# A change to a kernel

A Trainium2 kernel in Tile. Each change is traced through the code before it is run; then its result is given, and at the end why.

## The inputs

From the reference program:

~~~python
D_MODEL = 2048
BATCH = 1
SEQ = 256
DEPTH = 2
GRID_W = 64
HEAD_DIM = 128
N_HEADS = 16
N_KV = 4
GROUP = N_HEADS // N_KV
Q_WIDTH = N_HEADS * HEAD_DIM
KV_WIDTH = N_KV * HEAD_DIM
AXIS_DIM = HEAD_DIM // 2
ROPE_THETA = 10000.0
Q_BLOCK = 128
N_FOURIER_GROUPS = 4
FOURIER_GROUP_DIM = 256
F_WIDTH = N_FOURIER_GROUPS * FOURIER_GROUP_DIM
IN_WIDTH = Q_WIDTH + 2 * KV_WIDTH + F_WIDTH
N_BRANCHES = 2
MEM_TOKENS = 256
X_HEADS = 4
X_HEAD_DIM = 128
X_WIDTH = X_HEADS * X_HEAD_DIM
D_FF = 5632
CONV_WIDTH = 3
EPS = 1e-6
kernel_name = "hybrid_gqa_fourier_memxattn_convffn_encoder"
_drawn_inputs = setup_inputs
def setup_inputs(seed: int = 0) -> dict:
    key = jax.random.key(seed)
    ks = jax.random.split(key, 24)
    L = DEPTH
    def dense(k, shape, fan_in):
        return jax.random.normal(k, shape, jnp.float32) * (fan_in ** -0.5)
    def gain(k, shape):
        return 1.0 + 0.02 * jax.random.normal(k, shape, jnp.float32)
    return {
        'x': jax.random.normal(ks[0], (BATCH, SEQ, D_MODEL), jnp.float32),
        'mem': jax.random.normal(ks[1], (BATCH, MEM_TOKENS, D_MODEL), jnp.float32),
        'mix_pre_g': gain(ks[2], (L, D_MODEL)),
        'w_in': dense(ks[3], (L, D_MODEL, IN_WIDTH), D_MODEL),
        'q_norm_g': gain(ks[4], (L, HEAD_DIM)),
        'k_norm_g': gain(ks[5], (L, HEAD_DIM)),
        'w_attn_o': dense(ks[6], (L, Q_WIDTH, D_MODEL), Q_WIDTH),
        'w_four_o': dense(ks[7], (L, F_WIDTH, D_MODEL), F_WIDTH),
        'w_gate': dense(ks[8], (L, D_MODEL, N_BRANCHES * D_MODEL), D_MODEL),
        'b_gate': 0.01 * jax.random.normal(ks[9], (L, N_BRANCHES * D_MODEL), jnp.float32),
        'w_mix_o': dense(ks[10], (L, D_MODEL, D_MODEL), D_MODEL),
        'mix_post_g': gain(ks[11], (L, D_MODEL)),
        'xa_pre_g': gain(ks[12], (L, D_MODEL)),
        'mem_norm_g': gain(ks[13], (L, D_MODEL)),
        'w_xq': dense(ks[14], (L, D_MODEL, X_WIDTH), D_MODEL),
        'w_xkv': dense(ks[15], (L, D_MODEL, 2 * X_WIDTH), D_MODEL),
        'w_xo': dense(ks[16], (L, X_WIDTH, D_MODEL), X_WIDTH),
        'xa_post_g': gain(ks[17], (L, D_MODEL)),
        'ffn_pre_g': gain(ks[18], (L, D_MODEL)),
        'w_up': dense(ks[19], (L, D_MODEL, 2 * D_FF), D_MODEL),
        'conv_w': dense(ks[20], (L, CONV_WIDTH, 2 * D_FF), CONV_WIDTH),
        'conv_b': 0.01 * jax.random.normal(ks[21], (L, 2 * D_FF), jnp.float32),
        'w_down': dense(ks[22], (L, D_FF, D_MODEL), D_FF),
        'ffn_post_g': gain(ks[23], (L, D_MODEL)),
    }
def setup_inputs(seed=0):
    import zlib
    import numpy as np
    out = dict(_drawn_inputs(seed))
    spreads = {}
    factors = {'q_norm_g': 8.0,
     'k_norm_g': 8.0,
     'b_gate': 8.0,
     'mix_post_g': 2.939,
     'xa_pre_g': 3.614,
     'xa_post_g': 3.38,
     'ffn_pre_g': 2.933,
     'conv_b': 6.088,
     'ffn_post_g': 4.243}
    for name, (base, spread) in spreads.items():
        noise = np.random.default_rng([zlib.crc32(name.encode()), seed]).standard_normal(out[name].shape)
        drawn = base * np.exp(spread * noise) if base else spread * noise
        out[name] = __import__('jax').numpy.asarray(drawn.astype(out[name].dtype))
    for name, factor in factors.items():
        out[name] = (out[name] * factor).astype(out[name].dtype)
    return out
~~~

## The kernel

This version passes the check below. Parts that the changes do not touch are left out, as marked.

~~~python
from contextlib import ExitStack
from itertools import chain
import numpy as np
import concourse.bass as bass
import concourse.tile as tile
from concourse import mybir
from concourse._compat import with_exitstack
F32 = mybir.dt.float32
F32R = mybir.dt.float32r
AF = mybir.ActivationFunctionType
ALU = mybir.AluOpType
AX = mybir.AxisListType
PSUM = bass.MemoryType.PSUM
P = 128
D = 2048
T = 256
L = 2
KT = D // P
# ... lines 19 to 21 left out
DFF = 5632
NQ = 4
QK = DFF // P // NQ
EPS = 1e-6
UW = 2048
HW = 1024
EARLY = 2
O_MIXPRE, O_MIXPOST, O_XAPRE, O_MEMG, O_XAPOST, O_FFNPRE, O_FFNPOST = range(0, 112, 16)
O_BG, O_CW0, O_CW1, O_CW2, O_CB, O_QG, O_KG, NPAR = 112, 144, 232, 320, 408, 496, 497, 498
C_ID, C_COS, C_SIN, NCON = 0, 128, 384, 640
C_T1, C_CC, C_SC, NDFT = 0, 512, 1024, 1536
@with_exitstack
def encoder(ctx: ExitStack, tc: tile.TileContext, t, out):
    nc = tc.nc
    def pool(name, bufs=1, **kw):
        return ctx.enter_context(tc.tile_pool(name=name, bufs=bufs, **kw))
    cp = pool("const")
# ... lines 39 to 45 stand in the diff
    ps_pt = pool("ps_pt", 1, space=PSUM)
    ps_pv = pool("ps_pv", 1, space=PSUM)
    ones = cp.tile([P, P], F32, tag="ones", name="ones")
    nc.vector.memset(ones, 1.0)
    sides = cp.tile([P, 2], F32, tag="sides", name="sides")
    nc.vector.memset(sides, 0.0)
    for a in range(2):
        nc.vector.memset(sides[a * 64 : (a + 1) * 64, a : a + 1], 1.0)
    eps_t = cp.tile([P, 1], F32, tag="eps", name="eps_t")
    nc.vector.memset(eps_t, EPS)
    zero_t = cp.tile([P, 2], F32, tag="zero", name="zero_t")
    nc.vector.memset(zero_t, 0.0)
    con = cp.tile([P, NCON], F32, tag="con", name="con")
    ident = con[:, C_ID : C_ID + P]
    cos_t = con[:, C_COS : C_COS + T]
# ... lines 61 to 69 stand in the diff
        return t2.tile([P, 2, T], dt, tag="t2", name=name)
    def psum(name):
        return ps_mm.tile([P, 512], F32, tag="mm", name=name)
    def psum_pv(name):
        return ps_pv.tile([P, 512], F32, tag="pv", name=name)
# ... lines 75 to 81 stand in the diff
        def __init__(self, src, n=UW, cuts=None):
            self.cuts = cuts or [(c, min(HW, n - c)) for c in range(0, n, HW)]
            self.loaded = [load(src[:, c : c + m], m) for c, m in self.cuts]
            self.parts = []
        def split(self, pieces=2):
            i = len(self.parts)
# ... lines 88 to 94 stand in the diff
            i = max(i for i, (c, _) in enumerate(self.cuts) if c <= col)
            hi, lo = self.parts[i]
            c = col - self.cuts[i][0]
            return hi[:, c : c + width], lo[:, c : c + width]
    def unit(src, n=UW):
        w = Unit(src, n)
        w.split()
        return w
    def block(ps, w, col, a, first, last):
        hi, lo = w(col)
        nc.tensor.matmul(ps, hi, a, start=first, stop=False, skip_group_check=True)
        nc.tensor.matmul(ps[:, :T], lo, a[:, 0:T], start=False, stop=last, skip_group_check=True)
    def block_merged(ps, w, col, a, first, last):
        hi, lo = w(col)
        for i, (x, y) in enumerate(((hi, a[:, :T]), (hi, a[:, T:]), (lo, a[:, :T]))):
            nc.tensor.matmul(ps[:, :T], x, y, start=first and i == 0, stop=last and i == 2)
    def flat(a, kt):
        return a[:, kt].rearrange("p s n -> p (s n)")
    def ws_chunk(src, A, nkt, name="ws", blk=block, between=None):
        w = unit(src, nkt * P)
        ps = psum(name)
        for k in range(nkt):
            blk(ps, w, k * P, flat(A, k), k == 0, k == nkt - 1)
            if k == 8 and between is not None:
                between()
        return ps
    def ko_ws(src, A, dst):
        w = Unit(src[0])
        w.split(1)
        yield
        w.split()
        yield
        pss = [psum(f"ko{j}") for j in range(4)]
        for g in range(4):
            ahead = unit(src[g + 1]) if g < 3 else None
            yield
            for k in range(4):
                kt = 4 * g + k
                for j in range(4):
                    block_merged(pss[j], w, k * 512 + j * P, flat(A, kt), kt == 0, kt == KT - 1)
            w = ahead
            if g == 3:
                for j in range(4):
                    nc.scalar.copy(dst[j], pss[j][:, :T])
            yield
    def ko_as(src, A, pss, w0=None):
# ... lines 141 to 146 left out
        for g in range(4):
            ahead = unit(src[g + 1]) if g < 3 else None
            yield
            for k in range(4):
                kt = 4 * g + k
                hi, lo = w(k * 512, 512)
                for j in range(2):
                    ah = A[:, kt, 0, j * P : (j + 1) * P]
                    al = A[:, kt, 1, j * P : (j + 1) * P]
# ... lines 156 to 160 left out
    def run(gen):
        for _ in gen:
            pass
    def merge(ps, dst):
        b = tmp1("half")
        nc.scalar.copy(b, ps[:, T : 2 * T])
        nc.vector.tensor_add(dst, ps[:, :T], b)
    def split(src, dst):
        nc.scalar.copy(dst[:, 0], src)
        nc.vector.tensor_sub(dst[:, 1], src, dst[:, 0].bitcast(F32))
    def scaled_split(src, gain, dst):
        hi, lo = dst if isinstance(dst, list) else (dst[:, 0], dst[:, 1])
        nc.scalar.activation(hi, src, AF.Copy, scale=gain)
        return nc.vector.scalar_tensor_tensor(
            out=lo, in0=src, scalar=gain, in1=hi.bitcast(F32), op0=ALU.mult, op1=ALU.subtract
# ... lines 176 to 182 stand in the diff
            self.waiting = []
        def add(self, src):
            pair = len(src.shape) == 3
            if self.n < 2 and not (self.n and pair):
                sq = self.acc if pair else self.acc[:, self.n]
            else:
                sq = tmp2("sq") if pair else tmp1("sq1")
            nc.scalar.activation(sq, src, AF.Square)
            if 1 < self.n < self.ahead:
                acc = self.acc if pair else self.acc[:, self.n % 2]
                nc.gpsimd.tensor_add(acc, acc, sq)
            self.n += 2 if pair else 1
            if self.n == self.ahead:
                nc.gpsimd.tensor_add(self.acc[:, 0], self.acc[:, 0], self.acc[:, 1])
                self.waiting.append((self.acc[:, 0], self.n))
            elif self.n > self.ahead:
                self.waiting += [(sq[:, 0], 1), (sq[:, 1], 1)] if pair else [(sq, 1)]
        def flush(self):
            if self.seen == 0 and self.waiting:
                nc.tensor.matmul(self.ps[:, 0:2], ones, zero_t, start=True, stop=False, skip_group_check=True)
            for a, n in self.waiting:
                self.seen += n
                for j in range(2):
                    nc.tensor.matmul(
                        self.ps[:, j : j + 1],
                        a[:, j * P : (j + 1) * P],
                        ones[:, 0:1],
                        start=False,
                        stop=self.seen == KT,
                        skip_group_check=True,
                    )
            self.waiting = []
    def rstd(ps):
        s = sm.tile([P, 2], F32, tag="std_t", name="std_t")
        root = nc.scalar.activation(s, ps[:, 0:2], AF.Sqrt, scale=1.0 / D, bias=eps_t)
        r = sm.tile([P, 2], F32, tag="rstd_t", name="rstd_t")
        nc.vector.reciprocal(r, s)
        return r, root
    def spread(r, ps):
        n = r.shape[1]
        for j in range(n):
            dg = sm.tile([P, P], F32, tag="dg", name="dg", bufs=2)
            i = nc.vector.tensor_scalar_mul(dg, ident, r[:, j : j + 1])
            nc.tensor.matmul(ps[:, j * P : (j + 1) * P], ones, dg, start=True, stop=True, skip_group_check=True)
        return i
    def rsqrt(v, name):
        shape = list(v.shape)
        r = sm.tile(shape, F32, tag=f"{name}_r", name="r", bufs=1)
        nc.scalar.activation(r, v, AF.Sqrt)
        nc.vector.reciprocal(r, r)
        a = sm.tile(shape, F32, tag=f"{name}_a", name="a", bufs=1)
        nc.vector.scalar_tensor_tensor(out=a, in0=v, scalar=-0.5, in1=r, op0=ALU.mult, op1=ALU.mult)
        nc.vector.tensor_mul(a, a, r)
        nc.vector.scalar_tensor_tensor(out=r, in0=a, scalar=1.5, in1=r, op0=ALU.add, op1=ALU.mult)
        return r
    def sqrt_ahead(src):
# ... lines 239 to 301 stand in the diff
            passes = [(q[0], k[0]), (q[0], k[1]), (q[1], k[0])] if isinstance(q, list) else [(q, k)]
            for i, (a, b) in enumerate(passes):
                nc.tensor.matmul(sc[:, j], a[:, j * P : (j + 1) * P], b, start=i == 0, stop=i == len(passes) - 1)
        mx = sm.tile([P, 2], F32, tag="mx", name="mx")
        nc.vector.tensor_reduce(mx, sc, axis=AX.X, op=ALU.max)
        nb = sm.tile([P, 2], F32, tag="nb", name="nb")
        nc.vector.scalar_tensor_tensor(out=nb, in0=mx, scalar=-1.0, in1=qs, op0=ALU.mult, op1=ALU.mult)
        e = tmp2("e")
        su = sm.tile([P, 2], F32, tag="su", name="su")
        for j in range(2):
            nc.scalar.activation(
                e[:, j], sc[:, j], AF.Exp, scale=qs[:, j : j + 1], bias=nb[:, j : j + 1], accum_out=su[:, j : j + 1]
# ... lines 314 to 319 left out
    def att_out(h, e, v, o):
        pt = psum_pt("pt").rearrange("p (k n) -> p k n", k=2)
# ... lines 322 to 325 left out
        et = [tmp2("et", F32R), tmp2("et_lo", F32R)] if parted else [tmp2("et")]
# ... lines 327 to 339 left out
    def gains_of(p_, g0):
        return [p_[:, g0 + k : g0 + k + 1] for k in range(KT)]
    class Rows:
        def __init__(self, name):
            self.tiles = [big.tile([P, 8, 2, T], F32R, tag=tag, name=name) for tag in ("C", "D")]
        def __getitem__(self, key):
            return self.tiles[key[1] // 8][(key[0], key[1] % 8) + key[2:]]
    def operand(name):
        return big.tile([P, KT, 2, T], F32R, tag="A", name=name)
    sqrt_ahead(eps_t)
    par = pars[0]
    nc.sync.dma_start(par[:, :O_MIXPOST], t["par"][0][:, :O_MIXPOST])
    load_x(0, 2)
    w0 = Unit(t["w_vu"][0, 0, 0], cuts=[(0, 512), (512, 512), (1024, HW)])
    load_x(2, 2)
    nc.sync.dma_start(par[:, O_MIXPOST:], t["par"][0][:, O_MIXPOST:])
    A = operand("A_mix")
    pss_v = []
    feed = ko_as(t["w_vu"][0, 0], A, pss_v, w0)
    gains = gains_of(par, O_MIXPRE)
    sums = Sums("acc_x", psum_pt("ps_pre"), KT)
# ... lines 361 to 375 stand in the diff
    for l in range(L):
        kv = big.tile([P, 2, 8, T], F32R, tag="C", name="kv")
        k_hl = kv[:, 0].rearrange("p (k s) n -> p k s n", s=2)
        v_hl = [kv[:, 1, c : c + 4].rearrange("p (k a) n -> p k (a n)", k=2) for c in (0, 4)]
        kug = big.tile([P, 16, T], F32, tag="D", name="kug")
        k_r, early_gates = kug[:, 0:4], kug[:, 12 : 12 + 2 * EARLY]
        u_s = kug[:, 4:12].rearrange("p (k a) n -> p k (a n)", k=2)
        O = big.tile([P, NH, 2, T], F32R, tag="B", name="O")
        hb = sm.tile([P, 2 * KT], F32, tag="hb", name="hb", bufs=1)
        nc.vector.tensor_scalar_mul(hb, par[:, O_BG : O_BG + 2 * KT], 0.5)
        def token_major(pss, dst):
            for j in range(2):
                nc.scalar.activation(dst[:, j], pss[j], AF.Copy, scale=pre.t[:, j : j + 1])
        pss = []
# ... lines 390 to 396 stand in the diff
        token_major(pss, u_s[:, :, 0:512])
        pss = []
        run(ko_as(t["w_vu"][l, 2], A, pss))
        pre.everywhere()
        token_major(pss, u_s[:, :, 512:1024])
        def rope(raw, g, dst):
            x2 = tmp2("x2")
            for a, b in ((0, 32), (32, 0), (64, 96), (96, 64)):
                nc.scalar.activation(x2[a : a + 32], raw[b : b + 32], AF.Copy, scale=par[b : b + 32, g : g + 1])
            nc.vector.scalar_tensor_tensor(
                out=dst, in0=raw, scalar=par[:, g : g + 1], in1=cos_t[:, None, :].to_broadcast([P, 2, T]),
# ... lines 408 to 411 left out
        def heads(w, i, n, g, dst):
            raw = tmp2("raw")
# ... lines 414 to 417 left out
            sq = tmp2("hsq")
# ... lines 419 to 422 left out
            if dst is None:
                dst = tmp2("q")
# ... lines 425 to 445 left out
        before = None
        for j, n, g, dst, w0 in pairs:
# ... lines 448 to 455 left out
            if n is qs and j in (2, 4):
# ... lines 457 to 459 left out
                kk = k_r[:, i : i + 2]
# ... lines 461 to 466 left out
        F = big.tile([P, 8, 2, T], F32R, tag="F", name="F")
        def tokens(g):
            ab = tmp2("ab")
            ps = psum("dft1")
            for c in range(2):
                for k in range(2):
                    nc.tensor.matmul(
                        ps[:, c * T : (c + 1) * T],
                        u_s[:, k, (2 * g + c) * P : (2 * g + c + 1) * P],
                        dft_s[:, k],
                        start=k == 0,
                        stop=k == 1,
                    )
            nc.scalar.copy(ab.rearrange("p a n -> p (a n)"), ps)
            return ab
# ... lines 482 to 536 left out
        before = None
        for h in range(NH + 1):
# ... lines 539 to 547 left out
            parts = [lambda kt, j=j, p=p: p[:, kt, j * P : (j + 1) * P] for p in v_hl]
            before = att_out(h, e, parts, O) if h < NH else None
        run(early)
        def merged(c):
            a = tmp1("ao")
            merge(ws_chunk(t["w_ao"][l, c], O, KT, name="a"), a)
            nc.vector.scalar_tensor_tensor(out=a, in0=gates[c][0], scalar=1.0, in1=a, op0=ALU.add, op1=ALU.mult)
            nc.vector.tensor_add(a, a, gates[c][1])
            return a
        M = Rows("M")
        for c in range(KT):
# ... lines 559 to 600 stand in the diff
        def memory(c, MA, p_, msum=None):
            if c % 2 == 0:
                m = tmp2("m")
                nc.sync.dma_start(m, t["mem"][:, c * T : (c + 2) * T].rearrange("p (k n) -> p k n", k=2))
                held[:] = [m]
# ... lines 606 to 612 stand in the diff
            r, _ = rstd(ps)
            rm_t = cp.tile([P, 2], F32, tag="rm_t", name="rm_t")
            nc.vector.tensor_copy(rm_t, r)
            spread(rm_t, ps[:, T:])
            rm_b = mk[:, 0]
            nc.scalar.copy(rm_b, ps[:, T:])
        xb = big.tile([P, 12, T], F32, tag="D", name="xb")
        qx, kx = xb[:, 0:4], xb[:, 4:8]
        vx = xb[:, 8:12].rearrange("p (k a) n -> p k (a n)", k=2)
        def memory_key(src, MA, dst):
            w = unit(src)
            yield
            ps = psum_pt("kx")
            for k in range(KT):
                block(ps, w, k * P, flat(MA, k), k == 0, k == KT - 1)
# ... lines 628 to 641 stand in the diff
        pss = []
# ... lines 643 to 657 stand in the diff
            nc.scalar.activation(
                r, u, AF.Identity, scale=par[:, O_CW1 + c : O_CW1 + c + 1], bias=par[:, O_CB + c : O_CB + c + 1]
            )
            nc.vector.scalar_tensor_tensor(
                out=r[:, 1:T], in0=u[:, 0 : T - 1], scalar=par[:, O_CW0 + c : O_CW0 + c + 1], in1=r[:, 1:T],
                op0=ALU.mult, op1=ALU.add,
            )
            nc.vector.scalar_tensor_tensor(
                out=r[:, 0 : T - 1], in0=u[:, 1:T], scalar=par[:, O_CW2 + c : O_CW2 + c + 1], in1=r[:, 0 : T - 1],
                op0=ALU.mult, op1=ALU.add,
# ... lines 668 to 670 left out
        G = [None] * NQ
        def up(c):
            qt, i = divmod(c, QK)
            if i == 0:
                G[qt] = Rows("G") if qt % 2 == 0 else big.tile([P, QK, 2, T], F32R, tag="B", name="G")
# ... lines 676 to 682 stand in the diff
                    merge(ps, u)
                r.append(conv(u, b * NC + c, "cv"))
# ... lines 685 to 694 stand in the diff
        y = None
        for qt in range(NQ):
            until = min(NC, (qt + 1) * QK + (AHEAD if qt + 1 < NQ else 0))
            for c in range(done, until):
# ... lines 699 to 744 stand in the diff
    v = v.transpose(2, 1, 0, 3)
    if order is not None:
        v = v[order]
    return np.ascontiguousarray(v).reshape(v.shape[0], P, nk * P)
def _packed(w, nk, per):
    u = _units(w, None, 0, nk)
    return np.ascontiguousarray(u.reshape(-1, per, P, nk * P).transpose(0, 2, 1, 3)).reshape(-1, P, per * nk * P)
def _outer(w):
    k, n = w.shape
    v = w.reshape(4, 4, P, n // 512, 512).transpose(3, 0, 2, 1, 4)
    return np.ascontiguousarray(v).reshape(n // 512, 4, P, 2048)
def _cols(v):
# ... lines 757 to 762 stand in the diff
    c[:, C_ID : C_ID + P] = np.eye(P, dtype=np.float32)
    inv = (1.0 / (np.float32(10000.0) ** (np.arange(0, 64, 2, dtype=np.float32) / np.float32(64)))).astype(np.float32)
    tok = np.arange(T)
    pos = np.stack([tok // 64, tok % 64]).astype(np.float32)
    for half in range(2):
        ang = (inv[:, None] * pos[half][None, :]).astype(np.float32).astype(np.float64)
        for part in range(2):
            p0 = half * 64 + part * 32
            c[p0 : p0 + 32, C_COS : C_COS + T] = np.cos(ang)
            c[p0 : p0 + 32, C_SIN : C_SIN + T] = np.sin(ang) * (-1.0 if part == 0 else 1.0)
    n = np.arange(T)
    ang = 2.0 * np.pi * ((n[:, None] * n[None, :]) % T) / T
    s = np.concatenate([np.cos(ang)[:, :129], np.sin(ang)[:, 1:128]], axis=1)
    for col, m in ((C_T1, s), (C_CC, np.cos(ang) / T), (C_SC, np.sin(ang) / T)):
        d[:, col : col + 2 * T] = m.reshape(2, P, T).transpose(1, 0, 2).reshape(P, 2 * T)
# ... lines 778 to 784 stand in the diff
    pairs = [b * NC + c for c in range(NC) for b in range(2)]
    for l in range(L):
        for o, n in (
            (O_MIXPRE, "mix_pre_g"), (O_MIXPOST, "mix_post_g"), (O_XAPRE, "xa_pre_g"), (O_MEMG, "mem_norm_g"),
            (O_XAPOST, "xa_post_g"), (O_FFNPRE, "ffn_pre_g"), (O_FFNPOST, "ffn_post_g"), (O_BG, "b_gate"),
            (O_CB, "conv_b"), (O_QG, "q_norm_g"), (O_KG, "k_norm_g"),
        ):
            v = _cols(i[n][l])
            par[l, :, o : o + v.shape[1]] = v
        for j, o in enumerate((O_CW0, O_CW1, O_CW2)):
            par[l, :, o : o + 2 * NC] = _cols(i["conv_w"][l, j])
        w = i["w_in"][l]
        st["w_vu"].append(_outer(w[:, 2560:]))
        st["w_qk"].append(_units(w[:, :2560], list(range(16, 20)) + list(range(16)), 0, KT))
# ... lines 799 to 814 stand in the diff
    return a
def kernel(**inputs):
    import concourse.bacc as bacc
    from concourse.bass_utils import run_bass_kernel_spmd
    arrays = _layout({k: np.asarray(v) for k, v in inputs.items()})
    nc = bacc.Bacc("TRN2", target_bir_lowering=False, num_devices=1)
    t = {
# ... lines 822 to 830 stand in the diff
~~~

## The check

Each version is built for the chip and then run in the instruction-level simulator with its race detector on. The run must end, and the outputs must be finite and agree with the reference within bounds. A version can fail by a data race, a semaphore race, a deadlock, NaN or inf, wrong values, a read of memory that it has not written, or a refusal by the build. The simulator fills memory that was never written with NaN and refuses most reads of bytes that still belong to an earlier tile. Tile gives a tile its slot at its first write; tiles of one tag take their slots in the order in which the code first writes them, while other ready work may be reordered; a deadlock over slots is found when the kernel is built. The race detector takes semaphore waits and drains, with what follows from them, as order. Queue order serves between TensorE's matmuls and transposes, except in the row-tile case below; on another engine it does not order a compute instruction's write after an earlier compute instruction's read, whatever the distance. It also counts as data races, when nothing orders them, two engines on one PSUM bank and 32-partition quadrant, reads included; two matmuls from different row tiles of one tiling mode into one bank and quadrant; and two Pool instructions in which different Q7 cores both read or both write the same 16 partitions, the cores being counted from each operand's start partition. A wait on an engine's compute instruction covers its earlier compute instructions. Most reads of SBUF or PSUM bytes last written under another tensor's name are refused, padding included.

## Change 1, to the kernel above

~~~diff
--- before.py
+++ after.py
@@ -39,7 +39,8 @@
     big = pool("big")
     wp = pool("weights", 2)
     t1 = pool("tmp1", 5)
-    t2 = pool("tmp2", 5)
+    t2 = pool("tmp2", 4)
+    gp = pool("gains", 2)
     sm = pool("small", 4)
     ps_mm = pool("ps_mm", 4, space=PSUM)
     ps_sc = pool("ps_sc", 2, space=PSUM)
@@ -61,9 +62,10 @@
     sin_t = con[:, C_SIN : C_SIN + T]
     mk = cp.tile([P, 2, T], F32, tag="mk", name="mk")
     pars = [cp.tile([P, NPAR], F32, tag=f"par{l}", name=f"par{l}") for l in range(L)]
-    X = big.tile([P, KT, T], F32, tag="X", name="X")
+    X = big.tile([P, 2, D], F32, tag="X", name="X")
+    xf = big.tile([P, KT, T], F32, tag="F", name="xf")
     def load_x(k, n):
-        nc.sync.dma_start(X[:, k : k + n], t["x"][:, k * T : (k + n) * T].rearrange("p (k n) -> p k n", k=n))
+        nc.sync.dma_start(xf[:, k : k + n], t["x"][:, k * T : (k + n) * T].rearrange("p (k n) -> p k n", k=n))
     def tmp1(name, dt=F32):
         return t1.tile([P, T], dt, tag="t1", name=name)
     def tmp2(name, dt=F32):
@@ -75,7 +77,7 @@
     def psum_pt(name):
         return ps_pt.tile([P, 512], F32, tag="pt", name=name)
     def load(src, n=HW):
-        w = wp.tile([P, HW], F32, tag="w32", name="w32", bufs=5)
+        w = wp.tile([P, HW], F32, tag="w32", name="w32", bufs=4)
         nc.sync.dma_start(w[:, :n], src)
         return w
     class Unit:
@@ -88,7 +90,7 @@
             for (_, m), w in list(zip(self.cuts, self.loaded))[i : i + pieces]:
                 hi = wp.tile([P, HW], F32R, tag="whi", name="whi", bufs=4)
                 nc.scalar.copy(hi[:, :m], w[:, :m])
-                lo = wp.tile([P, HW], F32R, tag="wlo", name="wlo", bufs=3)
+                lo = wp.tile([P, HW], F32R, tag="wlo", name="wlo", bufs=4)
                 nc.vector.tensor_sub(lo[:, :m], w[:, :m], hi[:, :m].bitcast(F32))
                 self.parts.append((hi, lo))
         def __call__(self, col, width=P):
@@ -176,7 +178,7 @@
         )
     class Sums:
         def __init__(self, name, ps, ahead, acc=None):
-            self.acc = acc if acc is not None else sm.tile([P, 2, T], F32, tag="acc", name=name, bufs=1)
+            self.acc = acc if acc is not None else big.tile([P, 2, T], F32, tag="D", name=name)
             self.ps = ps
             self.ahead = ahead
             self.n = self.seen = 0
@@ -239,63 +241,146 @@
         j = sm.tile([P, 1], F32, tag="junk", name="junk")
         nc.scalar.activation(j, src, AF.Sqrt)
     class Pre:
-        def __init__(self, sums):
-            self.sums = sums
-        def tokens(self, eps=False):
-            self.sums.flush()
-            self.t, _ = rstd(self.sums.ps)
-            if eps:
-                self.et = sm.tile([P, 2], F32, tag="et", name="et", bufs=2)
-                nc.vector.tensor_scalar(
-                    self.et, self.sums.ps[:, 0:2], EPS / D, EPS * EPS, op0=ALU.mult, op1=ALU.add
-                )
+        def of_sums(self, sums):
+            sums.flush()
+            self.ps = sums.ps
+            self.t, _ = rstd(sums.ps)
+            self.eps(sums.ps[:, 0:2])
+        def of_squares(self, ss):
+            tot = sm.tile([P, 2], F32, tag="tot", name="tot")
+            nc.vector.reduce_sum(tot, ss, axis=AX.X)
+            self.t, _ = rstd(tot)
+            self.eps(tot)
+            self.ps = psum_pt("ps_pre")
+        def eps(self, tot):
+            self.et = sm.tile([P, 2], F32, tag="et", name="et", bufs=2)
+            nc.vector.tensor_scalar(self.et, tot, EPS / D, EPS * EPS, op0=ALU.mult, op1=ALU.add)
         def everywhere(self):
-            ps = self.sums.ps
-            spread(self.t, ps[:, T:])
+            spread(self.t, self.ps[:, T:])
             self.b = sm.tile([P, T], F32, tag="rb", name="rb", bufs=1)
-            nc.scalar.copy(self.b, ps[:, T:])
-    def post_pre(y, ysum, gains, A, feed, fill=None):
+            nc.scalar.copy(self.b, self.ps[:, T:])
+    def squares(src, dst):
+        nc.scalar.activation(tmp2("sq").rearrange("p a n -> p (a n)"), src, AF.Square, accum_out=dst)
+    def mm_rows(ps, S, k, j, w, col, first, last):
+        hi, lo = w(col, 512)
+        s = S[:, k]
+        ah, al = s[:, 0, j * P : (j + 1) * P], s[:, 1, j * P : (j + 1) * P]
+        nc.tensor.matmul(ps, ah, hi, start=first, stop=False)
+        nc.tensor.matmul(ps, ah, lo, start=False, stop=False)
+        nc.tensor.matmul(ps, al, hi, start=False, stop=last)
+    class Columns:
+        def __init__(self, src, A):
+            self.src, self.A, self.w = src, A, [None] * 4
+            self.ps = None
+        def prepare(self, g):
+            self.w[g] = unit(self.src[g])
+        def block(self, g, j):
+            if self.ps is None:
+                self.ps = [psum(f"as{i}") for i in range(2)]
+            for i in range(4):
+                k = 4 * g + i
+                mm_rows(self.ps[j], self.A, k, j, self.w[g], i * 512, k == 0, k == KT - 1)
+    class Out:
+        def __init__(self, row):
+            self.row = row
+            self.y = big.tile([P, 2, D], F32, tag="F", name="y")
+            self.ss = sm.tile([P, 2, 4], F32, tag="ss", name="ss")
+            self.r = [None, None]
+            self.g = {}
+        def gain(self, n):
+            g = gp.tile([P, 512], F32, tag="gb", name="gb")
+            nc.sync.dma_start(g, self.row[n * 512 : (n + 1) * 512].partition_broadcast(P))
+            self.g[n] = g
+        def at(self, j, n):
+            return self.y[:, j, n * 512 : (n + 1) * 512]
+        def take(self, j, n, ps, add):
+            src = ps
+            if add:
+                src = self.at(j, n)
+                nc.vector.tensor_add(src, src, ps)
+            squares(src, self.ss[:, j, n : n + 1])
+            nc.vector.tensor_mul(self.at(j, n), src, self.g[n])
+        def partial(self, j):
+            b = sm.tile([P, 1], F32, tag=f"part{j}", name="part", bufs=1)
+            nc.vector.reduce_sum(b, self.ss[:, j, 0:3], axis=AX.X)
+            nc.vector.tensor_scalar(b, b, 1.0 / D, EPS, op0=ALU.mult, op1=ALU.add)
+            return b
+        def factor(self, j, b):
+            s = sm.tile([P, 1], F32, tag="std1", name="std1")
+            nc.scalar.activation(s, self.ss[:, j, 3:4], AF.Sqrt, scale=1.0 / D, bias=b)
+            self.r[j] = sm.tile([P, 1], F32, tag="rstd1", name="rstd1")
+            nc.vector.reciprocal(self.r[j], s)
+    def products(src, S, nk, begin, finish, last, before_last):
+        late = []
+        for n in range(4):
+            begin(n)
+            pss = [psum(f"y{j}") for j in range(2)]
+            split_at = nk
+            if isinstance(last, tuple):
+                split_at = 0 if n >= last[0] else nk
+            elif n == 3:
+                split_at = last
+            for k0 in range(0, nk, 4):
+                m = min(4, nk - k0)
+                w = unit(src[n][:, k0 * 512 : (k0 + m) * 512], m * 512)
+                if n == 3 and k0 + m >= nk:
+                    before_last()
+                for k in range(k0, k0 + m):
+                    if k >= split_at:
+                        late.append((n, pss, k, w, (k - k0) * 512))
+                        continue
+                    for j in range(2):
+                        mm_rows(pss[j], S, k, j, w, (k - k0) * 512, k == 0, k == nk - 1)
+            if split_at == nk:
+                for j in range(2):
+                    finish(j, n, pss[j])
+            yield n
+        for j in range(2):
+            for n, pss, k, w, col in late:
+                mm_rows(pss[j], S, k, j, w, col, k == 0, k == nk - 1)
+                if k == nk - 1:
+                    finish(j, n, pss[j])
+            yield 4 + j
+    def renew(y, j, n, gains, A, ss):
+        x = X[:, j, n * 512 : (n + 1) * 512]
+        nc.vector.scalar_tensor_tensor(out=x, in0=y.at(j, n), scalar=y.r[j], in1=x, op0=ALU.mult, op1=ALU.add)
+        if A is None:
+            nc.sync.dma_start(out[:, j, n * 512 : (n + 1) * 512], x)
+            return
+        pt = ps_sc.tile([P, 4, P], F32, tag="sc", name="xt")
+        for i in range(4):
+            nc.tensor.transpose(pt[:, i], x[:, i * P : (i + 1) * P], ident)
+        for i in range(4):
+            k = 4 * n + i
+            scaled_split(pt[:, i], gains[k], [A[:, k, p, j * P : (j + 1) * P] for p in range(2)])
+        squares(x, ss[:, j, n : n + 1])
+    def boundary(y, steps, gains, A, cols, fill=None):
+        ss = None if A is None else sm.tile([P, 2, 4], F32, tag="ss_pre", name="ss_pre")
+        next(steps)
+        y.factor(0, y.partial(0))
+        next(steps)
+        last = y.partial(1)
         if fill is not None:
-            next(fill)
-        if feed is not None:
-            next(feed)
-        ysum.flush()
-        ps = ysum.ps
-        rt, root = rstd(ps)
-        diag = spread(rt, ps[:, T:])
-        if fill is not None:
-            next(fill)
+            run(fill)
+        for n in range(2):
+            renew(y, 0, n, gains, A, ss)
         if A is not None:
-            sums = Sums("acc_pre", psum_pt("ps_pre"), KT)
-        R = ps[:, T:]
-        for k in range(0, KT, 2):
-            for i in range(2 if k == 0 and A is not None else 1):
-                kk = slice(i, i + 1) if k == 0 and A is not None else slice(k, k + 2)
-                m = kk.stop - kk.start
-                d = tmp2("dx")
-                nc.vector.tensor_mul(d[:, :m], y[:, kk], R[:, None, :].to_broadcast([P, m, T]))
-                on_pool = k > 0 if A is not None else k % 8 != 2 and k != 14
-                (nc.gpsimd if on_pool else nc.vector).tensor_add(X[:, kk], X[:, kk], d[:, :m])
-                if k == 0 and i == 0:
-                    R = tmp1("rb_post")
-                    nc.scalar.copy(R, ps[:, T:])
+            for n in range(2):
+                cols.block(n, 0)
+        y.factor(1, last)
+        for n in range(2):
+            renew(y, 1, n, gains, A, ss)
+        if A is not None:
+            for n in range(2):
+                cols.block(n, 1)
+            for n in range(2, 4):
+                cols.prepare(n)
+        for j in range(2):
+            for n in range(2, 4):
+                renew(y, j, n, gains, A, ss)
                 if A is not None:
-                    for c in range(kk.start, kk.stop):
-                        lo = scaled_split(X[:, c], gains[c], A[:, c])
-                        if c == 0 or c % 4 == 1 or c % 4 == 3:
-                            with tc.issue_after(lo.ins):
-                                next(feed)
-            if A is not None:
-                if k >= 4:
-                    sums.add(X[:, k - 4 : k - 2])
-                if k == 6 and fill is not None:
-                    run(fill)
-            else:
-                nc.sync.dma_start(out[:, k * T : (k + 2) * T].rearrange("p (k n) -> p k n", k=2), X[:, k : k + 2])
-        if A is not None:
-            for k in (KT - 4, KT - 2):
-                sums.add(X[:, k : k + 2])
-        return None if A is None else Pre(sums)
+                    cols.block(n, j)
+        return ss
     def att_scores(q, k, qs):
         sc = ps_sc.tile([P, 2, T], F32, tag="sc", name="sc")
         for j in range(2):
@@ -361,15 +446,16 @@
     for k in range(KT):
         if k % 4 == 0 and k < 12:
             load_x(k + 4, 4)
-        scaled_split(X[:, k], gains[k], A[:, k])
+        scaled_split(xf[:, k], gains[k], A[:, k])
         if k == 1:
             next(feed)
             next(feed)
         if k % 2:
-            sums.add(X[:, k - 1 : k + 1])
+            sums.add(xf[:, k - 1 : k + 1])
             next(feed)
     nc.sync.dma_start(con, t["con"])
-    pre = Pre(sums)
+    nc.sync.dma_start(X, t["xt"])
+    pre = Pre()
     for l in range(1, L):
         nc.sync.dma_start(pars[l], t["par"][l])
     rm_b = rm_t = None
@@ -390,7 +476,10 @@
         feed = ko_as(t["w_vu"][l, 1], A, pss)
         for _ in range(4):
             next(feed)
-        pre.tokens(True)
+        if l == 0:
+            pre.of_sums(sums)
+        else:
+            pre.of_squares(ss)
         for j in range(2):
             scaled_split(pss_v[j], pre.t[:, j : j + 1], [v[:, j] for v in v_hl])
         run(feed)
@@ -559,42 +648,6 @@
             if c >= EARLY:
                 run(chain(gated(c, 0), gated(c, 1), fourier(c)))
             scaled_split(merged(c), 0.5, M[:, c])
-        def projected(src, A_in, nkt, per, g_post, between=None):
-            y = big.tile([P, KT, T], F32, tag="F", name="y")
-            ysum = Sums("acc_y", psum_pv("ps_post"), KT - 2)
-            gains = gains_of(par, g_post)
-            raw = None
-            for c0 in range(0, KT, per):
-                w = unit(src[c0 // per], per * nkt * P)
-                for i in range(per):
-                    c = c0 + i
-                    ps = psum("y")
-                    whole = per > 1 or c == KT - 1
-                    for k in range(nkt):
-                        (block_merged if whole else block)(
-                            ps, w, (i * nkt + k) * P, flat(A_in, k), k == 0, k == nkt - 1
-                        )
-                        if c == KT - 1 and k == 8:
-                            ysum.flush()
-                    if whole:
-                        ysum.add(ps[:, :T])
-                        nc.vector.tensor_scalar_mul(y[:, c], ps[:, :T], gains[c])
-                    else:
-                        if raw is None:
-                            raw = tmp2("yraw")
-                        r = raw[:, c % 2]
-                        merge(ps, r)
-                        nc.scalar.activation(y[:, c], r, AF.Copy, scale=gains[c])
-                        if c == KT - 2:
-                            ysum.add(r)
-                        elif c % 2:
-                            ysum.add(raw)
-                            raw = None
-                    if c == 1:
-                        sqrt_ahead(ysum.acc[:, 0, 0:1])
-                    if between is not None:
-                        between(c)
-            return y, ysum
         MA = big.tile([P, KT, 2, T], F32R, tag="B", name="MA")
         msum = Sums("acc_m", psum_pt("ps_m"), KT, mk) if l == 0 else None
         held = []
@@ -606,7 +659,20 @@
                 if msum is not None:
                     msum.add(m)
             scaled_split(held[0][:, c % 2], p_[:, O_MEMG + c : O_MEMG + c + 1], MA[:, c])
-        y, ysum = projected(t["w_mo"][l], M, KT, 1, O_MIXPOST, lambda c: memory(c, MA, par, msum))
+        y = Out(t["gpost"][l, 0])
+        A = operand("A_xa")
+        cols = Columns(t["w_xq"][l], A)
+        def taken(j, n, ps):
+            y.take(j, n, ps, False)
+        def ahead():
+            sqrt_ahead(y.ss[:, 0, 0:1])
+            for g in range(2):
+                cols.prepare(g)
+        steps = products(t["w_mo"][l], M, KT, y.gain, taken, 12, ahead)
+        for n in range(4):
+            next(steps)
+            for c in range(4 * n, 4 * n + 4):
+                memory(c, MA, par, msum)
         if l == 0:
             ps = msum.ps
             msum.flush()
@@ -628,14 +694,22 @@
             yield
             merge(ps, dst)
             nc.vector.tensor_mul(dst, dst, rm_b)
-        A = operand("A_xa")
-        feed = ko_ws(t["w_xq"][l], A, [qx[:, j] for j in range(4)])
-        pre = post_pre(y, ysum, gains_of(par, O_XAPRE), A, feed, memory_key(t["w_xk"][l, 1 if l else 0], MA, kx[:, 1 if l else 0]))
+        ss = boundary(y, steps, gains_of(par, O_XAPRE), A, cols, memory_key(t["w_xk"][l, 1 if l else 0], MA, kx[:, 1 if l else 0]))
+        qt = tmp2("qt"), tmp2("qt")
+        qt = [q.rearrange("p a n -> p (a n)") for q in qt]
+        for j in range(2):
+            nc.scalar.copy(qt[j], cols.ps[j])
         for j in range(2 if l else 1, 4):
             run(memory_key(t["w_xk"][l, j], MA, kx[:, j]))
         if l:
             nc.scalar.copy(kx[:, 0], kx_next)
-        pre.tokens()
+        for j in range(2):
+            pt = ps_sc.tile([P, 4, P], F32, tag="sc", name="qxt")
+            for h in range(4):
+                nc.tensor.transpose(pt[:, h], qt[j][:, h * P : (h + 1) * P], ident)
+            nc.scalar.copy(qx[:, :, j * P : (j + 1) * P], pt)
+        pre = Pre()
+        pre.of_squares(ss)
         qsx = sm.tile([P, 2], F32, tag="qsx", name="qsx")
         nc.vector.tensor_scalar_mul(qsx, pre.t, float(P) ** -0.5)
         ex = [att_scores(qx[:, h], kx[:, h], qsx) for h in range(4)]
@@ -643,15 +717,20 @@
         run(ko_as(t["w_xv"][l], MA, pss))
         for j in range(2):
             nc.scalar.activation(vx[:, j], pss[j], AF.Copy, scale=rm_t[:, j : j + 1])
-        OX = big.tile([P, 4, 2, T], F32R, tag="A", name="OX")
+        OX = big.tile([P, 4, 2, T], F32R, tag="C", name="OX")
         for h in range(4):
             run(att_out(h, ex[h], lambda kt, h=h: vx[:, kt, h * P : (h + 1) * P], OX))
-        y, ysum = projected(t["w_xo"][l], OX, 4, 4, O_XAPOST)
+        y = Out(t["gpost"][l, 1])
         A = operand("A_ff")
-        first = [tmp2("up0"), tmp2("up1")]
-        first = [first[j // 2][:, j % 2] for j in range(4)]
-        feed = ko_ws(t["w_up_ko"][l], A, first)
-        pre = post_pre(y, ysum, gains_of(par, O_FFNPRE), A, feed)
+        cols = Columns(t["w_up_ko"][l], A)
+        steps = products(t["w_xo"][l], OX, 4, y.gain, taken, (2,), ahead)
+        for n in range(4):
+            next(steps)
+        ss = boundary(y, steps, gains_of(par, O_FFNPRE), A, cols)
+        ut = tmp2("ut"), tmp2("ut")
+        ut = [u.rearrange("p a n -> p (a n)") for u in ut]
+        for j in range(2):
+            nc.scalar.copy(ut[j], cols.ps[j])
         def conv(u, c, name):
             nc.vector.tensor_mul(u, u, pre.b)
             r = tmp1(name)
@@ -676,7 +755,8 @@
             r = []
             for b in range(2):
                 if c < 2:
-                    u = first[2 * c + b]
+                    u = tmp1("u")
+                    nc.scalar.copy(u, firsts[c][:, b])
                 else:
                     u = tmp1("u")
                     ps = third[b] if c == 2 else ws_chunk(t["w_up"][l, 2 * (c - 2) + b], A, KT, name="up")
@@ -685,10 +765,17 @@
             nc.scalar.activation(r[0], r[0], AF.Gelu_apprx_tanh)
             nc.vector.tensor_mul(r[0], r[0], r[1])
             split(r[0], G[qt][:, i])
+        pre = Pre()
+        pre.of_squares(ss)
         third = [ws_chunk(t["w_up"][l, 0], A, KT, name="up")]
-        pre.tokens()
+        firsts = [ps_sc.tile([P, 2, T], F32, tag="sc", name="ut") for _ in range(2)]
+        for i in range(4):
+            for j in range(2):
+                nc.tensor.transpose(
+                    firsts[i // 2][:, i % 2, j * P : (j + 1) * P], ut[j][:, i * P : (i + 1) * P], ident
+                )
+        pre.everywhere()
         third.append(ws_chunk(t["w_up"][l, 1], A, KT, name="up"))
-        pre.everywhere()
         MA_next = None
         AHEAD = 1
         done = 0
@@ -699,46 +786,41 @@
                 up(c)
             done = until
             if qt == 0:
-                y = big.tile([P, KT, T], F32, tag="F", name="yf")
-            if qt == NQ - 1:
-                ysum = Sums("acc_f", psum_pv("ps_post"), KT - 2)
-                gains = gains_of(par, O_FFNPOST)
-            for c in range(KT):
-                last = qt == NQ - 1 and c == KT - 1
-                ps = ws_chunk(
-                    t["w_dn"][l, qt, c], G[qt], QK, "dn", block_merged if last else block, ysum.flush if last else None
-                )
+                y = Out(t["gpost"][l, 2])
+            more = qt == NQ - 1 and l + 1 < L
+            def first_or_more(j, n, ps, qt=qt):
                 if qt == 0:
-                    merge(ps, y[:, c])
-                elif last:
-                    nc.vector.tensor_add(y[:, c], y[:, c], ps[:, :T])
+                    nc.scalar.copy(y.at(j, n), ps)
+                elif qt < NQ - 1:
+                    nc.vector.tensor_add(y.at(j, n), y.at(j, n), ps)
                 else:
-                    nc.vector.tensor_add(y[:, c], y[:, c], ps[:, :T])
-                    nc.vector.tensor_add(y[:, c], y[:, c], ps[:, T:])
-                if qt == NQ - 1:
-                    if l + 1 < L:
-                        if c == 0:
-                            MA_next = Rows("MA_next")
+                    y.take(j, n, ps, True)
+            if more:
+                A = operand("A_mix")
+                cols = Columns(t["w_vu"][l + 1, 0], A)
+            def before_last(qt=qt, more=more):
+                if more:
+                    ahead()
+                elif qt == NQ - 1:
+                    sqrt_ahead(y.ss[:, 0, 0:1])
+            steps = products(t["w_dn"][l, qt], G[qt], QK, y.gain if qt == NQ - 1 else lambda n: None, first_or_more, 8 if qt == NQ - 1 else QK, before_last)
+            for n in range(4):
+                next(steps)
+                if more:
+                    if n == 0:
+                        MA_next = Rows("MA_next")
+                    for c in range(4 * n, 4 * n + 4):
                         memory(c, MA_next, pars[l + 1])
-                    if c == 3:
-                        sqrt_ahead(ysum.acc[:, 0, 0:1])
-                    if c >= KT - 2:
-                        ysum.add(y[:, c])
-                        nc.scalar.activation(y[:, c], y[:, c], AF.Copy, scale=gains[c])
-                    elif c % 2:
-                        ysum.add(y[:, c - 1 : c + 1])
-                        for i in (c - 1, c):
-                            nc.scalar.activation(y[:, i], y[:, i], AF.Copy, scale=gains[i])
+            if qt < NQ - 1:
+                run(steps)
         if l + 1 < L:
-            A = operand("A_mix")
-            pss_v = []
-            feed = ko_as(t["w_vu"][l + 1, 0], A, pss_v)
             kx_next = mk[:, 1]
             fill = memory_key(t["w_xk"][l + 1, 0], MA_next, kx_next)
-            pre = post_pre(y, ysum, gains_of(pars[l + 1], O_MIXPRE), A, feed, fill)
             par = pars[l + 1]
+            ss = boundary(y, steps, gains_of(par, O_MIXPRE), A, cols, fill)
+            pss_v = cols.ps
         else:
-            post_pre(y, ysum, None, None, None)
+            boundary(y, steps, None, None, None)
 def _units(w, order, k0, nk):
     k, n = w.shape
     v = w.reshape(k // P, P, n // P, P)[k0 : k0 + nk]
@@ -757,6 +839,12 @@
     return np.ascontiguousarray(v.reshape(-1, P).T)
 def _fm(x):
     return np.ascontiguousarray(x.T.reshape(KT, P, T).transpose(1, 0, 2)).reshape(P, KT * T)
+def _tm(x):
+    return np.ascontiguousarray(x.reshape(2, P, D).transpose(1, 0, 2))
+def _rows(w):
+    k, n = w.shape
+    v = w.reshape(k // P, P, n // 512, 512).transpose(2, 1, 0, 3)
+    return np.ascontiguousarray(v).reshape(n // 512, P, k // P * 512)
 def _constants():
     c = np.zeros((P, NCON), np.float32)
     d = np.zeros((P, NDFT), np.float32)
@@ -778,7 +866,8 @@
     return c, d
 def _layout(i):
     NC = DFF // P
-    a = {"x": _fm(i["x"][0]), "mem": _fm(i["mem"][0])}
+    a = {"x": _fm(i["x"][0]), "mem": _fm(i["mem"][0]), "xt": _tm(i["x"][0])}
+    a["gpost"] = np.stack([i[n] for n in ("mix_post_g", "xa_post_g", "ffn_post_g")], axis=1)
     a["con"], a["dft"] = _constants()
     par = np.zeros((L, P, NPAR), np.float32)
     st = {k: [] for k in ("w_vu", "w_qk", "w_g", "w_fo", "w_ao", "w_mo", "w_xk", "w_xv", "w_xq", "w_xo", "w_up_ko", "w_up", "w_dn")}
@@ -799,16 +888,16 @@
         st["w_g"].append(_units(i["w_gate"][l], [b * KT + c for c in range(KT) for b in range(2)], 0, KT))
         st["w_fo"].append(_packed(i["w_four_o"][l], 8, 2))
         st["w_ao"].append(_units(i["w_attn_o"][l], None, 0, KT))
-        st["w_mo"].append(_units(i["w_mix_o"][l], None, 0, KT))
+        st["w_mo"].append(_rows(i["w_mix_o"][l]))
         st["w_xk"].append(_units(i["w_xkv"][l][:, :512], None, 0, KT))
         st["w_xv"].append(_outer(i["w_xkv"][l][:, 512:])[0])
         st["w_xq"].append(_outer(i["w_xq"][l])[0])
-        st["w_xo"].append(_packed(i["w_xo"][l], 4, 4))
+        st["w_xo"].append(_rows(i["w_xo"][l]))
         w = i["w_up"][l]
         first = np.concatenate([w[:, c * P : (c + 1) * P] for c in pairs[:4]], axis=1)
         st["w_up_ko"].append(_outer(first)[0])
         st["w_up"].append(_units(w, pairs[4:], 0, KT))
-        st["w_dn"].append(np.stack([_units(i["w_down"][l], None, q * QK, QK) for q in range(NQ)]))
+        st["w_dn"].append(np.stack([_rows(i["w_down"][l][q * QK * P : (q + 1) * QK * P]) for q in range(NQ)]))
     a["par"] = par
     for k, v in st.items():
         a[k] = np.stack(v)
@@ -822,9 +911,9 @@
         k: nc.dram_tensor(f"in_{k}", v.shape, mybir.dt.from_np(v.dtype), kind="ExternalInput").ap()
         for k, v in arrays.items()
     }
-    out = nc.dram_tensor("out", (P, KT * T), F32, kind="ExternalOutput").ap()
+    out = nc.dram_tensor("out", (P, 2, D), F32, kind="ExternalOutput").ap()
     with tile.TileContext(nc) as tc:
         encoder(tc, t, out)
     r = run_bass_kernel_spmd(nc, [{f"in_{k}": v for k, v in arrays.items()}], core_ids=[0])
     got = r.results[0]["out"]
-    return np.ascontiguousarray(got.reshape(P, KT, T).transpose(1, 0, 2).reshape(D, T).T).reshape(1, T, D)
+    return np.ascontiguousarray(got.reshape(P, 2, D).transpose(1, 0, 2)).reshape(1, T, D)
~~~

### Trace

1. Hunks in order.
 - Pools: `tmp2` 5 to 4 slots, new `gains` with 2, `w32` 5 to 4, `wlo` 3 to 4.
 - `X` becomes `[P, 2, D]`, token-major; the feature-major input goes to `xf` in tag F.
 - `Sums.acc` moves to tag D.
 - `Pre` gains `of_sums`, `of_squares`, `eps`.
 - New `mm_rows`, `Columns`, `Out`, `products`, `renew`, `boundary` replace `post_pre` and `projected`.
 - Layer body: mix-out, `xq`, `xo`, first `up` block and `w_dn` use them; `OX` moves from tag A to C; `firsts` sits in two `ps_sc` tiles.
 - Host: `_tm`, `_rows`, `gpost`, output reshape.

2. Space. Change: `tmp2` -2048, `gains` +2·2048, `acc` -2048, `w32` -4096, `wlo` +4096, so 0. New small tags `tot`, `ss`, `ss_pre`, `std1`, `rstd1` (4 slots of 32 bytes) and two `part` tags add 704. Visible total: big A 32768, B 32768, C, D, F, X 16384 each = 131072; weights 49152; `tmp1` 5120; `tmp2` 8192; gains 4096; const about 9280. That is 206912 of about 212992 (208 KiB by the Trainium skill's SBUF page). The rest must hold `small`; the allocation of `dft_s` is left out. The total cannot be formed; a risk remains, but the growth is only 704 bytes. PSUM stays 4+2+1+1 = 8 banks.

3. Layouts. `_rows` gives `[n/512][P][k/P·512]`; `products` takes `src[n][:, k0*512 : (k0+m)*512]` and column `(k-k0)*512`. For `w_dn`, nk = 11 gives groups 4, 4, 3; the last has 1536 columns, cuts (0,1024),(1024,512); k = 10 asks column 1024, local column 0, width 512. It fits. `_outer` gives `[g][P][4·512]`, which `Columns.block` reads with `i * 512`. `_tm` puts token j·128+p at `[p, j]`, and the result is undone by the same transpose. Shapes agree.

4. `mm_rows`: stationary `ah` is features × 128 tokens, moving is 512 weights, output `[128 tokens, 512]`, one bank. Terms hi·hi, hi·lo, lo·hi; start at k = 0, stop at k = nk-1. For `w_mo` n = 3, k 0..11 run in the loop and 12..15 in the late part, on the same `pss`. For `xo`, `last=(2,)` makes n = 2 and 3 entirely late, and start still falls on k = 0. Each group has its own bank, so no start clears another group's bits.

5. Bank slots. At `xo`'s late part four `mm` tiles are live (n = 2, 3; j = 0, 1). `cols.ps` is first written in `cols.block(0, 0)`, after both `next(steps)`. At `w_mo` and `w_dn` two remain. No bank is needed by something its holder waits for. At layer 1 `pss_v = cols.ps` holds two while `ko_as` uses the other two, as before.

6. Does `ahead()` deadlock on `whi`? At `xo`, units n = 2 and n = 3 hold all four hi and lo slots, and `cols.prepare(0)`, `(1)` are written before the late matmuls in the code. Their first writes wait; the late matmuls need only `OX`, those four tiles and the `mm` banks, none from `prepare`. They are ready work and go ahead. `finish` needs a `tmp2` slot and `g[n]`, which is independent too. No cycle.

7. `fill` next: `memory_key` calls `unit(src)` for two more hi and lo tiles while `cols.w[0]`, `w[1]` hold four. It waits for `cols.block(0, 1)`, which waits for `renew(y, 1, 0)`, `y.factor(1, last)`, and the late matmuls. None reads `kx` or the fill's `tmp1` tile. `prepare(2)`, `(3)` follow the fill in the tag, and `block(2, …)` follows those. Acyclic.

8. Gains: `begin(n)` loads `gb`, 2 slots. At `xo`, g[0] and g[1] are released by the takes of n = 0, 1, then g[2], g[3] stay for the late takes. No third is asked for meanwhile. `gpost` is `(L, 3, D)`, so `t["gpost"][l, 1]` is one row; broadcasting a DMA source is legal.

9. `tmp2` at 4: cross attention makes `ex` with four live `e` tiles, filling the tag. `att_out` then writes `et`. If two tiles were written there, `et_lo` would wait for `e[1]`, whose transposes need the single `pt` bank still held for `et_lo`: a deadlock. The line is `if parted else [tmp2("et")]`; the definition of `parted` is left out. Self-attention passes a list `parts` of two operands, cross attention one lambda, and `OX` is fed from the unsplit F32 `vx`. One `et` is the consistent reading; it takes `e[0]`'s slot after its transposes, and no cycle remains.

10. In self attention the live set is `e`, `et` and `et_lo`; the projection before it has `raw`, `x2`, `hsq` and `q`, and `tokens` has `ab`. Those loops are left out in part, so whether four slots suffice is not settled by printed lines.

11. Tag D: `acc` is last read by `sums.flush()` in `of_sums`; `kug` is first written later, by `token_major`. `M`'s upper half is in D and read by the late k = 12..15; `xb`'s first write is the fill's `merge`, after both `next(steps)`. Tag C: `M`, then `OX`, then `G[0]`, each read out first. Tag F: `xf`, `F`, then the `y` tiles, whose last readers are the `renew` calls. Tag A: `A_ff` is last read by `up`; `operand("A_mix")` is made after `done = until` has reached NC.

12. Statistics. `take` puts the sum of squares in `ss[:, j, n]` before the gain multiply. `partial` takes columns 0..2 and gives sum/D + EPS; `factor` adds column 3 by `scale=1.0 / D, bias=b`. All of j = 0 is written at the first `next(steps)`, all of j = 1 at the second. `sqrt_ahead(y.ss[:, 0, 0:1])` comes after `take(0, 0)` at every call, including qt = 3. `ss_pre` gets all eight entries from `renew` before `of_squares`.

13. `renew`: VectorE takes `y`, `r[j]`, `x` in SBUF. Transposes write fp32 to a `ps_sc` bank. ScalarE and VectorE both read it; the Trainium skill's PSUM page calls overlap there an error, but Tile orders such pairs by bank. `tensor_add(src, src, ps)` has one PSUM input. `out=x` overlaps in place exactly.

14. `qx[:, :, j*P:(j+1)*P]` gets `[P, 4, 128]` from `qxt`. `firsts[i // 2][:, i % 2]` matches pairs order c, b; `up(0)`, `up(1)` copy them out, needing `tmp1` tiles only. `pre.everywhere()` precedes the first `conv`. In cross attention the `ps_pre` tile of `of_squares` is never written or read, so it needs no slot.

15. Late-bound names: `taken` and `ahead` read `y` and `cols` when called; each late part ends inside `boundary`, before `y` is rebound. `first_or_more` likewise.

16. Forecast: no certain fault follows. The riskiest new access is the two `prepare` units written ahead of the late matmuls in full `whi`/`wlo` tags, closed by the late matmuls reading nothing from `cols`. Next come four `tmp2` slots in the omitted attention lines, which would be a deadlock at build, and the tight space. A pass is the likelier outcome.

Verdict before the run: it passes the check (chance of passing: 77 in 100).

### Result

The version passed the check. It also gave the right result on a Trainium2 chip.

## Why change 1 passed

A near version read memory that it had not written, or went out of bounds:

~~~text
RuntimeError: Attempt to read data for sbuf tensor ss_7007 (id: 1158) accessed memory that's partially uninitialized
~~~

From that version to this one:

~~~diff
--- before.py
+++ after.py
@@ -357,8 +357,8 @@
     def boundary(y, steps, gains, A, cols, fill=None):
         ss = None if A is None else sm.tile([P, 2, 4], F32, tag="ss_pre", name="ss_pre")
-        parts = [y.partial(j) for j in range(2)]
         next(steps)
-        y.factor(0, parts[0])
+        y.factor(0, y.partial(0))
         next(steps)
+        last = y.partial(1)
         if fill is not None:
             run(fill)
@@ -368,5 +368,5 @@
             for n in range(2):
                 cols.block(n, 0)
-        y.factor(1, parts[1])
+        y.factor(1, last)
         for n in range(2):
             renew(y, 1, n, gains, A, ss)
~~~

The easiest place to break was the order between `y.partial(j)` and the late products. `partial` reads `self.ss[:, j, 0:3]`. For `t["w_xo"]` the call passes `(2,)`, so the products of n = 2 and n = 3 are all late, and `take` fills `ss[:, j, 2]` only inside a `next(steps)` of `boundary`.

Here `y.factor(0, y.partial(0))` follows the first `next(steps)`, and `last = y.partial(1)` follows the second, so every column read is already written. The near version ran `parts = [y.partial(j) for j in range(2)]` before either. Its message names tile `ss`, "partially uninitialized", which fits columns 0 and 1 written and 2 not. The message does not name the reader; likely it is the `reduce_sum` in `partial`, at the `w_xo` boundary. With `last` = 12 (`w_mo`) or 8 (the last `w_dn` pass) only n = 3 is late, so the early read would have been covered there.

The rule, that a tile's bytes must be written before they are read, comes from the check and the message. Dependency tracking follows the order of the code and cannot supply a later write. On a chip the early read would likely give wrong sums (not run).

The trace in hindsight. The forecast was right. Step 12 decided it: it placed all writes for j = 0 at the first `next(steps)` and for j = 1 at the second, and step 4 had noted that n = 2 and 3 are entirely late for `xo`. Step 16 ranked the `prepare` units as riskiest and did not name the `partial` order there. The result settles the doubts of step 2 (space) and steps 6 and 7 (slots). Step 9 guessed at `parted` and step 10 left the attention loops open because lines are left out; the pass shows that neither leads to a deadlock.

To carry over. When a generator defers some products, and a partial reduction is moved ahead of its last steps, list for each caller's argument which columns are written by then; the one with the most deferred work decides.
